# A change to a kernel

A Trainium2 kernel in Tile for eight cores. Each change is traced through the code before it is run; then its result is given, and at the end why.

## The inputs

From the reference program:

~~~python
D_MODEL = 2048
BATCH = 1
SEQ = 512
DEPTH = 1
PLE_DIM = 256
MIX_WIDTH = D_MODEL
LRU_WIDTH = MIX_WIDTH // 2
LRU_BLOCKS = 16
LRU_BLOCK_DIM = LRU_WIDTH // LRU_BLOCKS
CONV_WIDTH = 4
LRU_C = 8.0
HEAD_DIM = 64
N_HEADS = (MIX_WIDTH - LRU_WIDTH) // HEAD_DIM
N_KV = 4
HEADS_PER_KV = N_HEADS // N_KV
KV_W = N_KV * HEAD_DIM
CMP_LEN = 32
CMP_STRIDE = 16
CMP_HIDDEN = 256
SEL_BLOCK = 64
N_SELECT = 16
N_LOCAL_FORCED = 2
WINDOW = 512
Q_BLOCK = 128
SEL_Q_CHUNK = 32
N_BUCKETS = 32
MAX_DISTANCE = 128
D_FF = 4 * D_MODEL
NORM_EPS = 1e-6
NEG_INF = -1e30
FORCE_SCORE = 1e4
IN_SIZES = (LRU_WIDTH, LRU_WIDTH, N_HEADS * HEAD_DIM, KV_W, KV_W, KV_W, KV_W, KV_W, KV_W, 3 * N_HEADS)
IN_DIM = sum(IN_SIZES)
SPLIT_POINTS = tuple(int(v) for v in np.cumsum(IN_SIZES)[:-1])
kernel_name = "hymba_rglru_nsa_hybrid_layer"
~~~

The reference program's inputs, by name, type and shape, before any split over the cores:

~~~text
x: bfloat16 [1, 512, 2048]
p: bfloat16 [1, 1, 512, 256]
norm_mix_pre: bfloat16 [1, 2048]
norm_mix_post: bfloat16 [1, 2048]
norm_mlp_pre: bfloat16 [1, 2048]
norm_mlp_post: bfloat16 [1, 2048]
w_in: bfloat16 [1, 2048, 4656]
conv_w: bfloat16 [1, 4, 1024]
conv_b: bfloat16 [1, 1024]
lru_wa: bfloat16 [1, 16, 64, 64]
lru_ba: bfloat16 [1, 16, 64]
lru_wx: bfloat16 [1, 16, 64, 64]
lru_bx: bfloat16 [1, 16, 64]
lru_lambda: bfloat16 [1, 1024]
cmp_pe_k: bfloat16 [1, 32, 64]
cmp_w1_k: bfloat16 [1, 2048, 256]
cmp_w2_k: bfloat16 [1, 256, 64]
cmp_pe_v: bfloat16 [1, 32, 64]
cmp_w1_v: bfloat16 [1, 2048, 256]
cmp_w2_v: bfloat16 [1, 256, 64]
rel_bias: bfloat16 [32, 16]
gnorm_lru: bfloat16 [1, 1024]
gnorm_nsa: bfloat16 [1, 1024]
w_out: bfloat16 [1, 2048, 2048]
mlp_w1: bfloat16 [1, 2048, 8192]
mlp_w2: bfloat16 [1, 8192, 2048]
ple_gate: bfloat16 [1, 2048, 2048]
ple_proj: bfloat16 [1, 256, 2048]
~~~

## The kernel

This version passes the check below. Parts that the changes do not touch are left out, as marked.

~~~python
import math
import numpy as np
import ml_dtypes
import concourse.bass as bass
import concourse.tile as tile
from concourse.libnrt import PhysicalAddress, get_dma_mask_from_physical, logical_to_physical_core_id
from concourse import mybir
BF = mybir.dt.bfloat16
I32 = mybir.dt.int32
ET = mybir.EngineType
F32 = mybir.dt.float32
ALU = mybir.AluOpType
AF = mybir.ActivationFunctionType
AX = mybir.AxisListType
S = 512
D = 2048
KT = 16
NB = 32
EPS = 1e-6
NEG = -1e30
GC = 0.7978845608028654
RADIX = 16
NREV = 992
# ... lines 24 to 45 left out
def _bucket(n):
    if n < 16:
        return n
    v = 16 + int(math.log(n / 16.0) / math.log(8.0) * 16)
    return min(v, 31)
def _onehot_col(dist):
    col = np.zeros(33, np.float32)
    if dist < 0:
        col[32] = 1.0
        return col
    b = _bucket(dist)
    col[b] += 1.0
    col[31] -= 1.0
    return col
# ... lines 60 to 76 left out
def kernel(tc, ins, outs):
    nc = tc.nc
    V, A, G, T_, SP = nc.vector, nc.scalar, nc.gpsimd, nc.tensor, nc.sync
# ... lines 80 to 88 left out
    NV = 383 + NREV
    vec_d = nc.dram_tensor("vec_scratch", [2, NV], BF)
    from contextlib import ExitStack
    es = ExitStack()
    with es:
        def pool(name, bufs=1):
            return es.enter_context(tc.sbuf_pool(name=name, bufs=bufs))
        cst = pool("cst")
        R1, R2, R3, R4, R5, R6 = (pool(f"R{i}") for i in range(1, 7))
        wk = pool("wk")
        rot = pool("rot", 2)
        psA = es.enter_context(tc.psum_pool(name="psA", bufs=2))
        psS = es.enter_context(tc.psum_pool(name="psS", bufs=4))
        psO = es.enter_context(tc.psum_pool(name="psO", bufs=2))
        es.enter_context(tc.manual_schedule(engines={ET.PE, ET.Activation, ET.DVE, ET.Pool, ET.SP}))
        def mm(shape, name="mm"):
            return psA.tile(shape, F32, tag="mm", name=name)
        def after(dma, ins):
            tc.add_manual_dep(dma.ins, ins.ins.name,
                              mybir.DependencyInfo(mybir.DependencyClass.Sync, mybir.DependencyReason.DATA),
                              reason="load order")
        xst = [R1.tile([128, 4, 512], BF, offset=4096 * i, name=f"xst{i}") for i in range(4)]
        xT = [R1.tile([128, 4, S], BF, offset=16384 + 4096 * i, name=f"xT{i}") for i in range(4)]
        wu = [R2.tile([128, 8, 128], BF, offset=2048 * i, name=f"wu{i}") for i in range(2)]
        wgz = [R2.tile([128, 8, 128], BF, offset=4096 + 2048 * i, name=f"wgz{i}") for i in range(2)]
        cols = [("a", 256, 128), ("q", 384, 128), ("v", 640, 70)]
        wz = {}
        for nm, o, w in cols:
            wz[nm] = R2.tile([128, KT, w], BF, offset=o * KT * 2, name="wz_" + nm)
        cw1 = R2.tile([128, 32, 256], BF, offset=24832, name="cw1")
        oh = R3.tile([33, NV], BF, offset=0, name="oh")
        vrow = R3.tile([2, NV], BF, offset=2752, name="vrow")
        pst = cst.tile([128, 4, 256], BF, name="pst")
        wout = R6.tile([128, KT, 256], BF, offset=0, name="wout")
        wproj = cst.tile([128, 2, 256], BF, name="wproj")
        yl = R5.tile([128, 8, S], BF, offset=0, name="yl")
        yn = [R5.tile([128, 8, 256], BF, offset=8192 + 4096 * i, name=f"yn{i}") for i in range(2)]
        perm = cst.tile([128, 3, 128], BF, name="perm")
        ident, jrev, pswap = perm[:, 0, :], perm[:, 1, :], perm[:, 2, :]
        cf = cst.tile([128, 2], F32, name="cf")
        ones_f = cst.tile([128, 128], BF, name="ones_f")
        ones_b = cst.tile([128, 1], BF, name="ones_b")
        vst = cst.tile([32, 128], BF, name="vst")
        tab = cst.tile([33, 2], BF, name="tab")
        wab = cst.tile([128, 2, 128], BF, name="wab")
        qz = wk.tile([128, 4, S], BF, name="qz")
        vst0 = cst.tile([16, 128], BF, name="vst0")
        vst1 = cst.tile([3, 128], BF, name="vst1")
        hn = cst.tile([128, 4], F32, name="hn")
        vtok = wk.tile([128, 2, 4, 65], BF, name="vtok")
        V.memset(vtok[:], 1.0)
        vcs = wk.tile([32, 65], BF, name="vcs")
# ... lines 141 to 146 left out
        up = wk.tile([128, S + 3], F32, name="up")
        V.memset(up[:, 0:3], 0.0)
        kcT = wk.tile([128, 31], BF, name="kcT")
        V.memset(kcT[:], 0.0)
        sel = cst.tile([128, 2, 32], BF, name="sel")
        kS = wk.tile([128, S], BF, name="kS")
        kW = wk.tile([128, S], BF, name="kW")
# ... lines 154 to 156 left out
        def ld(out_, in_, us, dep=None):
            d = SP.dma_start(out=out_, in_=in_)
            tot = 0.0
            for prev, u in reversed(inflight):
                if tot >= 2.5:
                    after(d, prev)
                    break
                tot += u
            inflight.append((d, us))
            if dep is not None:
                after(d, dep)
            return d
        def ldw(nm, dst0, col, w):
            ld(wz[nm][:, :, dst0:dst0 + w], win[:, :, bass.ds(col, w)], 2.9 if w == 128 else 1.4)
        wabst = cst.tile([128, 2, 64], BF, name="wabst")
        pest = cst.tile([32, 128], BF, name="pest")
# ... lines 173 to 183 left out
        G.dma_start(out=vst[4:5, :], in_=ins["conv_b"][:, :])
        G.dma_start(out=vst[7:8, :], in_=ins["lru_lambda"][:, :])
        G.dma_start(out=vst[5:6, :], in_=ins["lru_ba"][0].rearrange("(o a) b -> o (a b)", o=1))
        G.dma_start(out=vst[6:7, :], in_=ins["lru_bx"][0].rearrange("(o a) b -> o (a b)", o=1))
        for j, nm in enumerate(("lru_wa", "lru_wx")):
            G.dma_start(out=wabst[:, j, :], in_=ins[nm][0].rearrange("b i j -> (b i) j"))
        G.dma_start(out=vst[8:9, :], in_=ins["gnorm_lru"][:, :])
        G.dma_start(out=pest[:, 0:64], in_=ins["cmp_pe_v"][0])
        G.dma_start(out=pest[:, 64:128], in_=ins["cmp_pe_k"][0])
        G.dma_start(out=vst1[0:1, :], in_=ins["gnorm_nsa"][:, :])
        G.dma_start(out=vst1[1:3, :], in_=ins["norm_mlp_pre"][0].rearrange("(a b) -> a b", b=128))
        G.dma_start(out=cf[:], in_=f_d[:, :])
        G.memset(qz[:], 0.0)
        G.memset(kS[64:128], 0.0)
        G.memset(kW[0:64], 0.0)
# ... lines 199 to 201 left out
        c16 = cst.tile([128, 1], F32, name="c16")
        G.memset(c16[:], 0.0625)
        G.tensor_copy(sel[:], ident[:, 0:2].unsqueeze(2).to_broadcast([128, 2, 32]))
        ldw("a", 0, grp * 64 + 3584 - par * 256, 64)
        ldw("a", 64, grp * 64 + 3072 + par * 1024, 64)
# ... lines 207 to 215 left out
        cw2 = cst.tile([128, 2, 2, 64], BF, name="cw2")
# ... lines 217 to 219 left out
        def dram_ap(off, dims):
            return bass.AP(tensor=base.tensor, offset=off, ap=dims)
        bz = cst.tile([128, 2, 256], BF, name="bz")
        bc = cst.tile([128, 2, 56], BF, name="bc")
        gpre = cst.tile([128, 16], F32, name="gpre")
        pt = psS.tile([128, 8, 128], BF, tag="s", name="tpv")
        T_.transpose(pt[:, 0, 0:16], vst0[:, :], ident[0:16, 0:16])
        V.tensor_copy(gpre[:], pt[:, 0, 0:16])
        def bias_rows():
            o = 0
            while o < NV:
                n = min(512, NV - o)
                pv = psS.tile([128, S], F32, tag="s", name="pv")
                T_.matmul(pv[0:2, 0:n], tab[:], oh[:, o:o + n], start=True, stop=True)
                A.copy(vrow[:, o:o + n], pv[0:2, 0:n])
                o += n
        ssx = cst.tile([128, 16], F32, name="ssx")
        def u_mm(c, ps, w):
            for kk in range(4):
                k = c * 4 + kk
                T_.matmul(ps[:], w[k // 8][:, k % 8, :], xT[c][:, kk, :], start=(k == 0), stop=(k == KT - 1))
        vec = cst.tile([128, 16], F32, name="vec")
        peT = cst.tile([128, 32], BF, name="peT")
        cvw, cvb = vec[:, 0:4], vec[:, 4:5]
        gl, gn, gmlp = vec[:, 8:9], vec[:, 9:10], vec[:, 10:12]
        lv = cst.tile([128, 8], F32, name="lv")
        bah, bxh, c1h, c1 = lv[:, 0:1], lv[:, 1:2], lv[:, 2:3], lv[:, 3:4]
        def small_vectors():
            pt = psS.tile([128, 8, 128], BF, tag="s", name="tpv2")
            T_.transpose(pt[:, 0, 0:32], vst[:, :], ident[0:32, 0:32])
            V.tensor_copy(vec[:, 0:9], pt[:, 0, 0:9])
            V.tensor_scalar(out=lv[:, 4:5], in0=vec[:, 7:8], scalar1=-1.0, scalar2=None, op0=ALU.mult)
            V.tensor_scalar(out=lv[:, 0:2], in0=vec[:, 5:7], scalar1=0.5, scalar2=None, op0=ALU.mult)
            V.tensor_tensor(out=lv[:, 5:6], in0=lv[:, 4:5], in1=vec[:, 7:8], op=ALU.min)
            for j in range(2):
                for b in range(2):
                    V.tensor_copy(wab[b * 64:(b + 1) * 64, j, b * 64:(b + 1) * 64], wabst[b * 64:(b + 1) * 64, j, :])
        def rstd(dst, src, n, nm):
            sh = list(src.shape)
            v = rot.tile(sh, F32, tag="nv", name=nm + "_v")
            V.tensor_scalar(out=v[:], in0=src, scalar1=1.0 / n, scalar2=EPS, op0=ALU.mult, op1=ALU.add)
            G.tensor_tensor(out=dst, in0=v[:], in1=hn[:, 0:sh[1]], op=ALU.pow)
        def x_stats(c):
            for t in range(4):
                junk = rot.tile([128, 512], BF, tag="junk2", name="junk")
                acc = ssx[:, t * 4 + c:t * 4 + c + 1]
                if t == 3 and c < 3:
                    V.scalar_tensor_tensor(out=junk[:], in0=xst[c][:, t, :], scalar=1.0, in1=xst[c][:, t, :],
                                           op0=ALU.mult, op1=ALU.mult, accum_out=acc)
                else:
                    A.activation(junk[:], xst[c][:, t, :], AF.Square, accum_out=acc)
        def x_trans(c):
            for kk in range(4):
                k = c * 4 + kk
                pt = psS.tile([128, 8, 128], BF, tag="s", name="tpx")
                for t in range(4):
                    T_.transpose(pt[:, t, :], xst[c][:, t, kk * 128:(kk + 1) * 128], ident)
                V.tensor_scalar(out=xT[c][:, kk, :], in0=pt[:, 0:4].rearrange("p a b -> p (a b)"),
                                scalar1=gpre[:, k:k + 1], scalar2=None, op0=ALU.mult)
        s4 = cst.tile([128, 4], F32, name="s4")
        rx = cst.tile([128, 4], F32, name="rx")
        dg = wk.tile([128, 2, 4, 128], BF, name="dg")
        rxp = wk.tile([128, 4], BF, name="rxp")
        rxd = wk.tile([128, 2, 4], F32, name="rxd")
        Rx = cst.tile([128, S], F32, name="Rx")
        wflat = vtok[:].rearrange("p a b c -> p (a b c)")
        def zmm(nm, name, spare=False, ps=None, ks=range(KT)):
            if ps is None:
                ps = psS.tile([128, S], F32, tag="s", name=name) if spare else mm([128, S], name)
            for k in ks:
                T_.matmul(ps[:], wz[nm][:, k, :], xT[k // 4][:, k % 4, :], start=(k == 0), stop=(k == KT - 1))
            return ps
        groups = [list(range(8))]
        def gather(cc, sem, dst, src, pat):
            inc = cc.remote_dma_broadcast_einops(dst, src, remote_sem=sem, repeat=pat)
            cc.wait_inc(sem, inc, acquire=[dst])
        P3 = "R p f -> S p R f"
        def phys(arm, r):
            lc = arm.logical - arm.logical % 8 + r
            return PhysicalAddress.from_phys(logical_to_physical_core_id(lc, arm.node_id_4) % 128, node_id=arm.node_id_4)
        def route(a, b):
            return get_dma_mask_from_physical(a.phys, b.phys)
        def swap(c, sem, buf):
            for arm in tc.SwitchCoreId([ET.Pool], n=256):
                r = arm.logical % 8
                me, peer = phys(arm, r), phys(arm, r ^ 1)
                c.remote_dma(buf[:, r % 2], buf[:, r % 2], remote_sem=sem, pid=peer.pnc, routing_id=peer.rid,
                             dma_engine_mask=route(me, peer))
                c.wait_inc(sem, bin(route(peer, me)).count("1"), acquire=[buf[:]])
        pg = mm([128, S], "pg")
        for _ in range(5):
            T_.matmul(pg[:], wflat[:, 0:128], wflat[:, 0:S], start=True, stop=True)
        x_trans(0); x_stats(0)
        pu = mm([128, S], "pu")
        u_mm(0, pu, wu)
        for _ in range(2):
            T_.matmul(pg[:], wflat[:, 0:128], wflat[:, 0:S], start=True, stop=True)
        x_trans(1); x_stats(1)
        u_mm(1, pu, wu)
# ... lines 319 to 324 left out
        small_vectors()
        A.activation(lv[:, 6:7], lv[:, 5:6], AF.Exp)
        A.activation(lv[:, 7:8], lv[:, 6:7], AF.Ln, bias=1.0)
        bias_rows()
        G.dma_start(out=vec_d[:, :], in_=vrow[:])
        V.tensor_copy(rxp[:], rx[:])
        V.tensor_copy(rxd[:, 0], rxp[:])
        V.tensor_tensor(out=rxd[:, 1], in0=rx[:], in1=rxd[:, 0], op=ALU.subtract)
        for t in range(4):
            for r in range(2):
                V.tensor_scalar(out=dg[:, r, t, :], in0=ident, scalar1=rxd[:, r, t:t + 1], scalar2=None, op0=ALU.mult)
        za = zmm("a", "za", True, ks=range(11))
        pr = psS.tile([128, S], F32, tag="s", name="pr")
        for r in range(2):
            T_.matmul(pr[:], ones_f[:], dg[:, r].rearrange("p a b -> p (a b)"), start=(r == 0), stop=(r == 1))
        A.copy(Rx[:], pr[:])
        zmm("a", "za", ps=za, ks=range(11, KT))
        zs = R4.tile([128, 2, S], BF, offset=0, name="zs")
        vx = wk.tile([128, 2, 4, 64], BF, name="vx")
        kv = es.enter_context(ExitStack())
        ca = kv.enter_context(tc.collective(replica_groups=groups, sems=2, shared_outs=[zs[:], vx[:]], stream="kv"))
        V.tensor_tensor(out=zs[:, bass.ds(vpar, 1), :].rearrange("p a t -> p (a t)"), in0=za[:], in1=Rx[:], op=ALU.mult)
        swap(ca, ca.sems[0], zs)
        u_mm(2, pu, wu); u_mm(3, pu, wu)
        u_mm(2, pg, wgz); u_mm(3, pg, wgz)
        A.dma_start(out=bz[:], in_=dram_ap(0, [[1, 128], [NV, 2], [1, 256]]))
        for a in range(8):
            A.dma_start(out=bc[a * 16:(a + 1) * 16, :, 0:55], in_=dram_ap(383 + a, [[62, 16], [NV, 2], [1, 55]]))
        pt = psS.tile([128, 8, 128], BF, tag="s", name="tpv3")
        T_.transpose(pt[:, 0, 0:32], pest[:, :], ident[0:32, 0:32])
        T_.transpose(pt[:, 1, 0:3], vst1[:, :], ident[0:3, 0:3])
        V.tensor_tensor(out=up[:, 3:], in0=pu[:], in1=Rx[:], op=ALU.mult)
        xc = R1.tile([128, S], F32, offset=2048, name="xc")
        V.tensor_scalar(out=xc[:], in0=up[:, 3:], scalar1=cvw[:, 3:4], scalar2=cvb, op0=ALU.mult, op1=ALU.add)
        V.scalar_tensor_tensor(out=lv[:, 5:6], in0=lv[:, 4:5], scalar=0.0, in1=lv[:, 7:8], op0=ALU.max, op1=ALU.add)
        for j in range(3):
            V.scalar_tensor_tensor(out=xc[:], in0=up[:, j:j + S], scalar=cvw[:, j:j + 1], in1=xc[:],
                                   op0=ALU.mult, op1=ALU.add)
        xcb = wk.tile([128, S], BF, name="xcb")
        V.tensor_copy(xcb[:], xc[:])
        pq = zmm("q", "pq", True, ks=range(6))
        p_r = psS.tile([128, S], F32, tag="s", name="p_r")
        T_.matmul(p_r[:], wab[:, 0, :], xcb[:], start=True, stop=True)
        p_i = psS.tile([128, S], F32, tag="s", name="p_i")
        T_.matmul(p_i[:], wab[:, 1, :], xcb[:], start=True, stop=True)
        zmm("q", "pq", ps=pq, ks=range(6, KT))
        V.tensor_scalar(out=lv[:, 2:3], in0=lv[:, 5:6], scalar1=-4.0, scalar2=None, op0=ALU.mult)
        V.tensor_scalar(out=lv[:, 3:4], in0=lv[:, 5:6], scalar1=-8.0, scalar2=None, op0=ALU.mult)
        V.tensor_copy(peT[:], pt[:, 0, 0:32])
        V.tensor_copy(vec[:, 9:12], pt[:, 1, 0:3])
        gz = R1.tile([128, S], F32, offset=4096, name="gz")
        V.tensor_tensor(out=gz[:], in0=pg[:], in1=Rx[:], op=ALU.mult)
        tcb = wk.tile([128, S], BF, name="tcb")
        lo, hi = slice(0, 64), slice(64, 128)
        def pick(dst, ps_, odd):
            V.tensor_copy(dst[ps_, :], zs[ps_, odd, :])
        pick(tcb, lo, 1); pick(tcb, hi, 0)
        blk = wk.tile([128, 32, 31], BF, name="blk")
        tview = bass.AP(tensor=tcb[:].tensor, offset=tcb[:].offset, ap=[list(tcb[:].ap[0]), [1, 32], [16, 31]])
        V.tensor_tensor(out=blk[:], in0=tview, in1=peT[:].unsqueeze(2).to_broadcast([128, 32, 31]), op=ALU.add)
        tr = R1.tile([128, S], F32, offset=6144, name="tr")
        A.activation(tr[:], p_r[:], AF.Tanh, scale=0.5, bias=bah)
        ti = R1.tile([128, S], F32, offset=8192, name="ti")
        A.activation(ti[:], p_i[:], AF.Tanh, scale=0.5, bias=bxh)
        g2 = R1.tile([128, S], F32, offset=10240, name="g2")
        A.activation(g2[:], gz[:], AF.Square)
        la = R1.tile([128, S], F32, offset=12288, name="la")
        A.activation(la[:], tr[:], AF.Exp, scale=c1h, bias=c1h)
        A.activation(tr[:], tr[:], AF.Exp, scale=c1, bias=c1)
        qsb = wk.tile([128, S], BF, name="qsb")
        V.scalar_tensor_tensor(out=qsb[:], in0=pq[:], scalar=0.125, in1=Rx[:], op0=ALU.mult, op1=ALU.mult)
        pick(kS, lo, 0); pick(kW, hi, 1)
        V.tensor_copy(qz[0:64, 2, :], qsb[0:64, :])
        V.tensor_copy(qz[64:128, 1, :], qsb[64:128, :])
        V.tensor_scalar(out=tr[:], in0=tr[:], scalar1=1.0 - 2.0 ** -24, scalar2=-1.0, op0=ALU.min, op1=ALU.mult)
        V.scalar_tensor_tensor(out=ti[:], in0=ti[:], scalar=1.0, in1=xc[:], op0=ALU.add, op1=ALU.mult)
        sg = wk.tile([128, 4, 6], F32, name="sg")
        rxh = wk.tile([128, 4], F32, name="rxh")
        V.tensor_scalar(out=rxh[:], in0=rx[:], scalar1=0.5, scalar2=None, op0=ALU.mult)
        pvs = {}
        def v_mm(t):
            pv = psS.tile([128, S], F32, tag="s", name="pvt")
            pvs[t] = pv
            for k in range(KT):
                T_.matmul(pv[:, 0:70], xT[k // 4][:, k % 4, t * 128:(t + 1) * 128], wz["v"][:, k, :],
                          start=(k == 0), stop=(k == KT - 1))
        def v_ev(t):
            pv = pvs[t]
            V.tensor_scalar(out=vx[:, bass.ds(vpar, 1), t, :].rearrange("p a d -> p (a d)"), in0=pv[:, 0:64],
                            scalar1=rx[:, t:t + 1], scalar2=None, op0=ALU.mult)
            V.tensor_scalar(out=sg[:, t, :], in0=pv[:, 64:70], scalar1=rxh[:, t:t + 1], scalar2=None, op0=ALU.mult)
        hcb = wk.tile([128, 2, 2, 31], BF, name="hcb")
        phk = mm([128, 2, 31], "phk")
        phv = mm([128, 2, 31], "phv")
        def cmp_hidden():
            for m in range(2):
                for l in range(32):
                    T_.matmul(phk[:, m, :], cw1[64:128, l, m * 128:(m + 1) * 128], blk[64:128, l, :],
                              start=(l == 0), stop=(l == 31))
                    T_.matmul(phv[:, m, :], cw1[0:64, l, m * 128:(m + 1) * 128], blk[0:64, l, :],
                              start=(l == 0), stop=(l == 31))
        pqs = psS.tile([128, S], F32, tag="s", name="pqs")
        T_.matmul(pqs[:], pswap, qsb[:], start=True, stop=True)
        A.copy(qz[0:64, 3, :], pqs[0:64, :])
        A.copy(qz[64:128, 0, :], pqs[64:128, :])
        cmp_hidden()
        V.tensor_scalar(out=g2[:], in0=g2[:], scalar1=0.044715, scalar2=1.0, op0=ALU.mult, op1=ALU.add)
        V.tensor_tensor(out=g2[:], in0=g2[:], in1=gz[:], op=ALU.mult)
        A.activation(g2[:], g2[:], AF.Tanh, scale=GC)
        A.activation(tr[:], tr[:], AF.Sqrt, scale=0.0625, bias=c16[:])
        G.tensor_tensor(out=ti[:], in0=ti[:], in1=tr[:], op=ALU.mult)
        for t in range(4):
            v_mm(t)
        for t in range(4):
            v_ev(t)
        swap(ca, ca.sems[1], vx)
        kv.close()
        A.activation(sg[:], sg[:], AF.Tanh)
        V.scalar_tensor_tensor(out=gz[:], in0=g2[:], scalar=1.0, in1=gz[:], op0=ALU.add, op1=ALU.mult)
        ylo = wk.tile([128, S], BF, name="ylo")
        hg = [R4.tile([128, 8, 2, 256], BF, offset=8192 * i, name=f"hg{i}") for i in range(2)]
        cc1 = es.enter_context(ExitStack())
        ssl = cst.tile([128, 8, 4], F32, name="ssl")
        ssn = [cst.tile([128, 8, 2], F32, name=f"ssn{i}") for i in range(2)]
        sso = [cst.tile([128, 8, 2], F32, name=f"sso{i}") for i in range(2)]
        ssh = [cst.tile([128, 8, 2], F32, name=f"ssh{i}") for i in range(2)]
        cc = cc1.enter_context(tc.collective(
            replica_groups=groups, sems=10,
            shared_outs=[t[:] for t in [yl, ssl, *yn, *ssn, *sso, *hg]]))
        semi = iter(cc.sems)
        ylg = wk.tile([128, S], BF, name="ylg")
        nmx = [R1.tile([128, 128], BF, offset=29696 + 256 * t, name=f"nmx{t}") for t in range(4)]
        mTc = [R1.tile([128, 256], BF, offset=30720 + 512 * i, name=f"mTc{i}") for i in range(2)]
        for m_ in (*nmx, *mTc):
            G.memset(m_[:], 0.0)
        V.tensor_tensor_scan(tr[:], la[:], ti[:], 0.0, ALU.mult, ALU.add)
        G.tensor_tensor(out=ylo[:], in0=tr[:], in1=gz[:], op=ALU.mult)
        G.tensor_tensor(out=ylg[:], in0=ylo[:], in1=gl.to_broadcast([128, S]), op=ALU.mult)
        gather(cc, next(semi), yl[:], ylg[:], P3)
        ysq = wk.tile([128, S], BF, name="ysq")
        wo_v = ins["w_out"][0].rearrange("(k p) c -> p k c", p=128)
        ld(pst[:], ins["p"][0, 0].rearrange("(t p) c -> p t c", p=128), 0.8)
        ld(wproj[:], ins["ple_proj"][0].rearrange("(k p) c -> p k c", p=128), 0.4)
        ld(wout[:, 0:8], wo_v[:, 0:8], 1.6)
        ld(wout[:, 8:16], wo_v[:, 8:16], 1.6)
        xo = cst.tile([128, 4, 256], BF, name="xo")
        ld(xo[:], xv[:, :, bass.ds(pid * 256, 256)], 0.8)
        gp = cst.tile([128, 2, 256], BF, name="gp")
        for j, nm in enumerate(("norm_mix_post", "norm_mlp_post")):
            ld(gp[:, j], ins[nm][0:1, :].to_broadcast([128, 256]), 0.2)
        w1v = ins["mlp_w1"][0].rearrange("(k p) c -> p k c", p=128)
        w1c = [R3.tile([128, KT, 256], BF, offset=8192 * i, name=f"w1c{i}") for i in range(4)]
        def ld_w1(i, dep=None):
            for hh in range(2):
                ld(w1c[i][:, 8 * hh:8 * hh + 8], w1v[:, 8 * hh:8 * hh + 8, i * 256:(i + 1) * 256], 1.6, dep)
        ld_w1(0)
        ld_w1(1)
        def ld_w2(lo, hi, dep):
            for i in range(lo, hi):
                if i < 8:
                    ld(w2[i][:], w2v[:, 8 * i:8 * i + 8], 1.6, dep)
                else:
                    ld(wg[:, 8 * (i - 8):8 * (i - 7)], wgv[:, 8 * (i - 8):8 * (i - 7)], 1.6, dep)
        w2 = [R2.tile([128, 8, 256], BF, offset=4096 * i, name=f"w2_{i}") for i in range(8)]
        wg = R2.tile([128, KT, 256], BF, offset=32768, name="wg")
        w2v = ins["mlp_w2"][0].rearrange("(k p) c -> p k c", p=128)
        wgv = ins["ple_gate"][0].rearrange("(k p) c -> p k c", p=128)
        h1 = wk.tile([128, 2, 2, 31], F32, name="h1")
        h2_ = wk.tile([128, 2, 2, 31], F32, name="h2c")
        def cmp_act():
            V.tensor_copy(h1[:, 0], phk[:])
            V.tensor_copy(h1[:, 1], phv[:])
            V.tensor_tensor(out=h2_[:], in0=h1[:], in1=h1[:], op=ALU.mult)
            V.tensor_scalar(out=h2_[:], in0=h2_[:], scalar1=0.044715, scalar2=1.0, op0=ALU.mult, op1=ALU.add)
            V.tensor_tensor(out=h2_[:], in0=h2_[:], in1=h1[:], op=ALU.mult)
            A.activation(h2_[:], h2_[:], AF.Tanh, scale=GC)
        def cmp_fin():
            pkc = mm([128, 2, 64], "pkc")
            for m in range(2):
                T_.matmul(pkc[0:64, 0, 0:31], cw2[:, 0, m, :], hcb[:, 0, m, :], start=(m == 0), stop=(m == 1))
            for m in range(2):
                T_.matmul(pkc[0:31, 1, :], hcb[:, 1, m, :], cw2[:, 1, m, :], start=(m == 0), stop=(m == 1))
            V.tensor_scalar(out=kcT[0:64, :], in0=pkc[0:64, 0, 0:31], scalar1=0.5, scalar2=None, op0=ALU.mult)
            V.tensor_scalar(out=vcs[0:31, 0:64], in0=pkc[0:31, 1, :], scalar1=0.5, scalar2=None, op0=ALU.mult)
        def lru_sq():
            psq = psS.tile([128, S], F32, tag="s", name="psq")
            for t in range(4):
                T_.matmul(psq[:, t:t + 1], ysq[:, t * 128:(t + 1) * 128], ones_b[:], start=True, stop=True)
            sslo = cst.tile([128, 4], F32, name="sslo")
            V.tensor_copy(sslo[:], psq[:, 0:4])
            gather(cc, next(semi), ssl[:], sslo[:], P3)
        pTa = [[R1.tile([128, 384], BF, offset=16384 + 768 * j, name=f"pTa0_{j}") for j in range(4)],
               [R1.tile([128, 896], BF, offset=20480 + 1792 * j, name=f"pTa1_{j}") for j in range(4)]]
        pTc = [R1.tile([32, 2, 256], BF, offset=27648 + 1024 * i, name=f"pTc{i}") for i in range(2)]
        nmc = [cst.tile([128, 4], BF, name=f"nmc{i}") for i in range(2)]
        po = {}
        PJ = (1, 3, 0, 2)
        def qs(j, lo, hi):
            return qz[:, PJ.index(j), lo * 128:hi * 128]
        def keys(j):
            return (kS, kW)[j % 2]
        def scores(t, gs=None, later=None):
            n = (t + 1) * 128
            per = (4, 2, 1, 1)[t]
            for g0 in (range(0, 4, per) if gs is None else gs):
                ps = psS.tile([128, per, 512 // per], F32, tag="s", name="ps")
                for g in range(per):
                    j = PJ[g0 + g]
                    T_.matmul(ps[:, g, 0:n], qs(j, t, t + 1), keys(j)[:, 0:n], start=True, stop=False)
                    w = min(n, 256)
                    T_.matmul(ps[:, g, n - w:n], jrev, bz[:, j // 2, 256 - w:256], start=False, stop=True)
                def red(g0=g0, ps=ps):
                    V.tensor_reduce(nmx[t][:].rearrange("p (g c) -> p g c", c=32)[:, g0:g0 + per, 0], ps[:, :, 0:n], axis=AX.X, op=ALU.max, negate=True)
                if later is None:
                    red()
                else:
                    later.append(red)
        def max_rows(half):
            pt = psS.tile([128, 8, 128], BF, tag="s", name="tpm")
            for i in range(2):
                T_.transpose(pt[:, i, :], nmx[half * 2 + i][:], ident)
            for p in (2, 0, 3, 1):
                r = slice(32 * p, 32 * p + 1)
                V.tensor_copy(qz[r, p, half * 256:half * 256 + 256], pt[r, 0:2, :].rearrange("p a b -> p (a b)"))
        def probs(half, j):
            h = j // 2
            dst = pTa[half][j]
            lo = half * 2
            for b0 in range(0, lo + 2, 2):
                ps = psS.tile([128, S], F32, tag="s", name="pst")
                o = 0
                for b in (b0, b0 + 1):
                    f = max(b, lo)
                    w = (lo + 2 - f) * 128
                    bq = [q for q in range(f, lo + 2) if q - b in (0, 1)]
                    T_.matmul(ps[:, o:o + w], keys(j)[:, b * 128:(b + 1) * 128], qs(j, f, lo + 2), start=True, stop=not bq)
                    for q in bq:
                        d = 128 if q == b else 0
# ... lines 563 to 566 left out
        def pv(half, j):
            h, a = j // 2, j % 2
            for i in range(2):
                t = half * 2 + i
                if t not in po:
                    po[t] = psO.tile([128, 6, 65], F32, tag="o", name="po")
# ... lines 573 to 579 left out
        def cmp_scores(half, later=None):
            ps = psS.tile([128, 4, 128], F32, tag="s", name="psc")
# ... lines 582 to 587 left out
            def red():
                V.tensor_reduce(nmc[half][:], ps[:, :, 0:31], axis=AX.X, op=ALU.max, negate=True)
# ... lines 590 to 593 left out
        def cmp_rows(half):
            pt = psS.tile([128, 8, 128], BF, tag="s", name="tpmc")
            for i in range(2):
                T_.transpose(pt[0:2, i, :], nmc[half][:, 2 * i:2 * i + 2], ident)
            V.tensor_copy(mTc[half][0:2], pt[0:2, 0:2, :].rearrange("p a b -> p (a b)"))
        def cmp_probs(half):
            lo = half * 2
            ps = psS.tile([128, 2, 256], F32, tag="s", name="pstc")
            for h in range(2):
                T_.matmul(ps[0:31, h, :], kcT[:], qs(2 * h, lo, lo + 2), start=True, stop=False)
                for i in range(2):
                    c0 = 8 * (3 - lo - i)
                    T_.matmul(ps[0:31, h, i * 128:(i + 1) * 128], bc[:, h, c0:c0 + 31], jrev, start=False, stop=False)
                T_.matmul(ps[0:31, h, :], sel[:, h, 0:31], mTc[half][:], start=False, stop=True)
            A.activation(pTc[half][0:31], ps[0:31], AF.Exp)
        def cmp_pv(half):
            for i in range(2):
                t = half * 2 + i
                for h in range(2):
                    T_.matmul(po[t][:, h * 3, :], pTc[half][0:31, h, i * 128:(i + 1) * 128], vcs[0:31, :], start=True, stop=True)
        pT = R1.tile([128, 2, S], BF, offset=14336, name="pT")
        ppj = cst.tile([128, 4, 256], BF, name="ppj")
        def p_proj():
            for k in range(2):
                pt = psA.tile([128, 8, 128], BF, tag="mm", name="tpp")
                for t in range(4):
                    T_.transpose(pt[:, t, :], pst[:, t, k * 128:(k + 1) * 128], ident)
                A.copy(pT[:, k, :], pt[:, 0:4].rearrange("p a b -> p (a b)"))
            yield
            for t in range(4):
                pp = psS.tile([128, 256], F32, tag="s", name="pp")
                for k in range(2):
                    T_.matmul(pp[:], pT[:, k, t * 128:(t + 1) * 128], wproj[:, k, :], start=(k == 0), stop=(k == 1))
                A.activation(ppj[:, t, :], pp[:], AF.Copy, scale=0.5)
                yield
        ssno = [cst.tile([128, 2], F32, name=f"ssno{i}") for i in range(2)]
        ssoo = [cst.tile([128, 2], F32, name=f"ssoo{i}") for i in range(2)]
        ssho = [cst.tile([128, 2], F32, name=f"ssho{i}") for i in range(2)]
        ynT = [cst.tile([128, 256], BF, name=f"ynT{i}") for i in range(2)]
        ytbs, yts = {}, {}
        last = {}
        def norm(half):
            ts = (half * 2, half * 2 + 1)
            cf6 = rot.tile([128, 2, 6], F32, tag="cf6", name="cf6")
            yt = R1.tile([128, 2, 128], F32, offset=2048 + 1024 * half, name="yt")
            yw = R1.tile([128, 2, 6, 64], F32, offset=4096 + 3072 * half, name="yw")
            ytb = rot.tile([128, 2, 128], BF, tag="ytb", name="ytb")
            ytbs[half] = ytb
            yts[half] = yt
            for i, t in enumerate(ts):
                V.reciprocal(cf6[:, i, :], po[t][:, :, 64])
            V.tensor_tensor(out=cf6[:], in0=cf6[:], in1=sg[:, ts[0]:ts[0] + 2, :], op=ALU.mult)
            for i, t in enumerate(ts):
                V.tensor_tensor(out=yw[:, i], in0=po[t][:, :, 0:64], in1=cf6[:, i].unsqueeze(2).to_broadcast([128, 6, 64]), op=ALU.mult)
            w3 = yw[:].rearrange("p i (h a) d -> p (i h) a d", a=3)
            yv = yt[:].rearrange("p i (h d) -> p (i h) d", h=2)
            V.tensor_tensor(out=yv, in0=w3[:, :, 0], in1=w3[:, :, 1], op=ALU.add)
            V.tensor_tensor(out=ytb[:].rearrange("p i (h d) -> p (i h) d", h=2), in0=yv, in1=w3[:, :, 2], op=ALU.add)
        def send_yn(half):
            ptn = psS.tile([128, 8, 128], BF, tag="s", name="tpn")
            for i in range(2):
                T_.transpose(ptn[:, i, :], ytbs[half][:, i], ident)
            last["yn", half] = V.tensor_scalar(out=ynT[half][:], in0=ptn[:, 0:2].rearrange("p a b -> p (a b)"), scalar1=gn, scalar2=None, op0=ALU.mult)
            gather(cc, next(semi), yn[half][:], ynT[half][:], P3)
            for i in range(2):
                A.activation(yts[half][:, i], ytbs[half][:, i], AF.Square, accum_out=ssno[half][:, i:i + 1])
            gather(cc, next(semi), ssn[half][:], ssno[half][:], P3)
        rl = cst.tile([128, 4], F32, name="rl")
        sl4 = cst.tile([128, 4], F32, name="sl4")
        hres = cst.tile([128, 4, 256], F32, name="hres")
        def outproj(half):
            o = rot.tile([128, 2, 256], F32, tag="o", name="o")
            pls = []
            for i in range(2):
# ... lines 668 to 670 left out
                for k in range(8):
                    T_.matmul(pl[:, 0, :], yl[:, k, t * 128:(t + 1) * 128], wout[:, k, :], start=(k == 0), stop=(k == 7))
            yield
            for i in range(2):
                t = half * 2 + i
                A.activation(o[:, i, :], pls[i][:, 0, :], AF.Copy, scale=rl[:, t:t + 1])
            yield
            rn = rot.tile([128, 2], F32, tag="rn", name="rn")
            sn2 = rot.tile([128, 2], F32, tag="sn2", name="sn2")
            V.reduce_sum(sn2[:], ssn[half][:].rearrange("p r t -> p t r"), axis=AX.X)
            rstd(rn[:], sn2[:], 1024, f"rn{half}")
            for i in range(2):
                pn = mm([128, 2, 256], "pn")
                for k in range(8):
                    T_.matmul(pn[:, 0, :], yn[half][:, k, i * 128:(i + 1) * 128], wout[:, 8 + k, :], start=(k == 0), stop=(k == 7))
                V.scalar_tensor_tensor(out=o[:, i, :], in0=pn[:, 0, :], scalar=rn[:, i:i + 1], in1=o[:, i, :], op0=ALU.mult, op1=ALU.add)
                junk = rot.tile([128, 256], BF, tag="junk2", name="junk2")
                A.activation(junk[:], o[:, i, :], AF.Square, accum_out=ssoo[half][:, i:i + 1])
                if i == 0:
                    yield
            gather(cc, next(semi), sso[half][:], ssoo[half][:], P3)
            yield
            so2 = rot.tile([128, 2], F32, tag="so2", name="so2")
            ro = rot.tile([128, 2], F32, tag="ro", name="ro")
            V.reduce_sum(so2[:], sso[half][:].rearrange("p r t -> p t r"), axis=AX.X)
            rstd(ro[:], so2[:], D, f"ro{half}")
            hgT = cst.tile([128, 2, 256], BF, name=f"hgT{half}")
# ... lines 698 to 701 left out
            for i in range(2):
                hb = rot.tile([128, 256], BF, tag="hb", name="hb")
                V.tensor_tensor(out=hb[:], in0=o[:, i, :], in1=xo[:, half * 2 + i, :], op=ALU.add)
                hbs.append(hb)
            yield
            pt = psS.tile([128, 2, 2, 128], BF, tag="s", name="tph")
# ... lines 708 to 710 left out
            for m in range(2):
                last[half] = V.tensor_scalar(out=hgT[:, m, :], in0=pt[:, m].rearrange("p a b -> p (a b)"), scalar1=gmlp[:, m:m + 1], scalar2=None, op0=ALU.mult)
            gather(cc, next(semi), hg[half][:].rearrange("p r m t -> p r (m t)"), hgT[:].rearrange("p m t -> p (m t)"), P3)
            yield
            for i in range(2):
                t = half * 2 + i
                V.tensor_tensor(out=hres[:, t, :], in0=o[:, i, :], in1=xo[:, t, :], op=ALU.add)
                junk = rot.tile([128, 256], BF, tag="junk2", name="junk2")
                A.activation(junk[:], hres[:, t, :], AF.Square, accum_out=ssho[half][:, i:i + 1])
            yield
        def adv(g, n=1):
            for _ in range(n):
                next(g, None)
        pj = p_proj()
        cmp_act()
        scores(0)
        V.tensor_copy(vtok[:, :, :, 0:64], vx[:])
        V.scalar_tensor_tensor(out=hcb[:], in0=h2_[:], scalar=1.0, in1=h1[:], op0=ALU.add, op1=ALU.mult)
        scores(1)
        cmp_fin()
        A.activation(ysq[:], ylo[:], AF.Square)
        red0 = []
        scores(2, (0,), red0)
        max_rows(0)
        adv(pj)
        cmp_scores(0)
# ... lines 737 to 739 left out
        probs(0, 1); pv(0, 0)
        V.tensor_scalar(out=sg[:], in0=sg[:], scalar1=0.5, scalar2=0.5, op0=ALU.mult, op1=ALU.add)
        V.tensor_scalar(out=sg[:, 0, :].rearrange("p (r a) -> p r a", r=2)[:, :, 0],
                        in0=sg[:, 0, :].rearrange("p (r a) -> p r a", r=2)[:, :, 0],
                        scalar1=cf[:, 0:1], scalar2=None, op0=ALU.mult)
        red0[0]()
        probs(0, 2); pv(0, 1); cmp_probs(0)
        scores(2, (1,))
        probs(0, 3); pv(0, 2); cmp_pv(0)
        scores(2, (2,))
        pv(0, 3)
        red2 = []
        scores(2, (3,), red2)
        cmp_scores(1, red2)
        scores(3, (0,), red2)
        norm(0)
        op0, op1 = outproj(0), outproj(1)
        adv(op0)
        V.reduce_sum(sl4[:], ssl[:].rearrange("p r t -> p t r"), axis=AX.X)
        rstd(rl[:], sl4[:], 1024, "rl")
        send_yn(0)
        adv(op0)
        ld_w1(2, last["yn", 0])
        for r in red2:
            r()
        scores(3, (1, 2, 3))
        adv(op0)
        max_rows(1); cmp_rows(1)
# ... lines 768 to 779 left out
        adv(op0)
        ld_w1(3, last["yn", 1])
        ld_w2(0, 3, last["yn", 1])
        hid = [[R1.tile([128, 8, 2, 256], BF, offset=8192 * i, name=f"hid0_{i}") for i in range(4)], []]
        ho = [R5.tile([128, 4, 512], BF, offset=4096 * i, name=f"ho{i}") for i in range(2)]
        phs = {}
        def up_mm(half, mp, ms=(0, 1)):
            if 0 in ms:
                phs[half, mp] = mm([128, 2, 256], "ph")
            ph = phs[half, mp]
            for m in ms:
                for k in range(KT):
                    T_.matmul(ph[:, m, :], w1c[mp][:, k, m * 128:(m + 1) * 128], hg[half][:, k // 2, k % 2, :],
                              start=(k == 0), stop=(k == KT - 1))
        def up_ev(half, mp):
            rl_ = rot.tile([128, 512], BF, tag="relu", name="rl_")
            A.activation(rl_[:], phs[half, mp][:].rearrange("p a b -> p (a b)"), AF.Relu)
            last["up", half, mp] = V.tensor_tensor(out=ho[half][:, mp], in0=rl_[:], in1=rl_[:], op=ALU.mult)
        def mlp_up(half, mp):
            up_mm(half, mp)
            up_ev(half, mp)
        def send_hid(c2, sem, half, mp):
            gather(c2, sem, hid[half][mp][:].rearrange("p r m t -> p r (m t)"), ho[half][:, mp], P3)
        mlp_up(0, 0)
        ld_w2(3, 10, last["up", 0, 0])
# ... lines 805 to 812 left out
        up_ev(0, 2)
        cc1.close()
        with tc.collective(replica_groups=groups, sems=6, shared_outs=[t[:] for t in [*hid[0], *ssh]], stream="hid0") as c2:
            for mp in range(3):
                send_hid(c2, c2.sems[mp], 0, mp)
            adv(op1)
            mlp_up(0, 3)
            send_hid(c2, c2.sems[3], 0, 3)
            for h in range(2):
                gather(c2, c2.sems[4 + h], ssh[h][:], ssho[h][:], P3)
        for mp in range(4):
            mlp_up(1, mp)
            hid[1].append(R3.tile([128, 8, 2, 256], BF, offset=8192 * mp, name=f"hid1_{mp}"))
        with tc.collective(replica_groups=groups, sems=4, shared_outs=[t[:] for t in hid[1]], stream="hid1") as c2:
            for mp in range(4):
                send_hid(c2, c2.sems[mp], 1, mp)
        h2g = [R4.tile([128, 8, 2, 128], BF, offset=4096 * i, name=f"h2g{i}") for i in range(4)]
        ssf = [cst.tile([128, 8, 1], F32, name=f"ssf{i}") for i in range(4)]
        ssfo = [cst.tile([128, 1], F32, name=f"ssfo{i}") for i in range(4)]
        outr = [(R5 if t < 2 else R6).tile([128, 8, 256], BF, offset=(8192 if t < 2 else 0) + 4096 * (t % 2), name=f"outr{t}")
                for t in range(4)]
        c3 = es.enter_context(tc.collective(replica_groups=groups, sems=12,
                                            shared_outs=[t[:] for t in [*h2g, *ssf, *outr]], stream="post"))
        sem3 = iter(c3.sems)
        h2 = hres
        rh = cst.tile([128, 4], F32, name="rh")
        fs = {}
        def rh_calc(half):
            sh2 = rot.tile([128, 2], F32, tag="sh2", name="sh2")
            V.reduce_sum(sh2[:], ssh[half][:].rearrange("p r t -> p t r"), axis=AX.X)
            V.tensor_scalar(out=sh2[:], in0=sh2[:], scalar1=1.0 / D, scalar2=EPS, op0=ALU.mult, op1=ALU.add)
            V.reciprocal(rh[:, 2 * half:2 * half + 2], sh2[:])
        def down(t):
# ... lines 846 to 852 left out
            f = rot.tile([128, 256], F32, tag="f", name="f")
            fs[t] = f
            A.activation(f[:], pf[:], AF.Copy, scale=rh[:, t:t + 1])
            junk = rot.tile([128, 256], BF, tag="junk2", name="junk2")
# ... lines 857 to 860 left out
        def post_a(t):
            f = fs[t]
            sf = rot.tile([128, 1], F32, tag="sf", name="sf")
            rf = rot.tile([128, 1], F32, tag="rf", name="rf")
            V.reduce_sum(sf[:], ssf[t][:].rearrange("p r t -> p (r t)"), axis=AX.X)
            rstd(rf[:], sf[:], D, f"rf{t}")
            if t == 3:
                V.tensor_tensor(out=obs[0][:], in0=obs[0][:], in1=ppj[:, 0, :], op=ALU.mult)
            V.scalar_tensor_tensor(out=f[:], in0=f[:], scalar=rf[:], in1=gp[:, 1, :], op0=ALU.mult, op1=ALU.mult)
            hb = rot.tile([128, 256], BF, tag="hb", name="hb2")
            V.tensor_tensor(out=hb[:], in0=f[:], in1=hres[:, t, :], op=ALU.add)
            hbp[t] = hb
        def post_b(t):
            f, hb = fs[t], hbp[t]
            h2T = rot.tile([128, 2, 128], BF, tag="h2T", name="h2T")
            pt = psS.tile([128, 8, 128], BF, tag="s", name="tph2")
            for m in range(2):
                T_.transpose(pt[:, m, :], hb[:, m * 128:(m + 1) * 128], ident)
            V.tensor_copy(h2T[:], pt[:, 0:2, :])
            gather(c3, next(sem3), h2g[t][:].rearrange("p r m t -> p r (m t)"), h2T[:].rearrange("p m t -> p (m t)"), P3)
            if t < 3:
                res(t)
        def res(t):
            V.tensor_tensor(out=h2[:, t, :], in0=fs[t][:], in1=hres[:, t, :], op=ALU.add)
            V.tensor_tensor(out=h2[:, t, :], in0=h2[:, t, :], in1=ppj[:, t, :], op=ALU.add)
        def ple_a(t):
            pgt = psS.tile([128, 256], F32, tag="s", name="pgt")
            for k in range(KT):
                T_.matmul(pgt[:], h2g[t][:, k // 2, k % 2, :], wg[:, k, :], start=(k == 0), stop=(k == KT - 1))
            th = rot.tile([128, 256], F32, tag="th", name="th")
            obs[t] = th
            A.activation(th[:], pgt[:], AF.Tanh, scale=0.5)
        def ple_b(t):
            th = obs[t]
            if t:
                V.tensor_tensor(out=th[:], in0=th[:], in1=ppj[:, t, :], op=ALU.mult)
            ob = cst.tile([128, 256], BF, name=f"ob{t}")
            V.tensor_tensor(out=ob[:], in0=th[:], in1=h2[:, t, :], op=ALU.add)
            A.copy(outr[t][:, 0, :], ob[:])
            obf[t] = ob
# ... lines 901 to 932 left out
~~~

## The check

Each version is built for the chip and then run in the instruction-level simulator with its race detector on. The run must end, and the outputs must be finite and agree with the reference within bounds. A version can fail by a data race, a semaphore race, a deadlock, NaN or inf, wrong values, a read of memory that it has not written, or a refusal by the build. The simulator fills memory that was never written with NaN and refuses most reads of bytes that still belong to an earlier tile. Tile gives a tile its slot at its first write; tiles of one tag take their slots in the order in which the code first writes them, while other ready work may be reordered; a deadlock over slots is found when the kernel is built.

## Change 1, to the kernel above

~~~diff
--- before.py
+++ after.py
@@ -309,6 +309,10 @@
         pg = mm([128, S], "pg")
         for _ in range(5):
             T_.matmul(pg[:], wflat[:, 0:128], wflat[:, 0:S], start=True, stop=True)
+        zs = R4.tile([128, 2, S], BF, offset=0, name="zs")
+        vx = wk.tile([128, 2, 4, 64], BF, name="vx")
+        kv = es.enter_context(ExitStack())
+        ca = kv.enter_context(tc.collective(replica_groups=groups, sems=2, shared_outs=[zs[:], vx[:]], stream="kv"))
         x_trans(0); x_stats(0)
         pu = mm([128, S], "pu")
         u_mm(0, pu, wu)
@@ -338,11 +342,8 @@
         for r in range(2):
             T_.matmul(pr[:], ones_f[:], dg[:, r].rearrange("p a b -> p (a b)"), start=(r == 0), stop=(r == 1))
         A.copy(Rx[:], pr[:])
+        A.activation(lv[:, 6:7], lv[:, 5:6], AF.Tanh)
         zmm("a", "za", ps=za, ks=range(11, KT))
-        zs = R4.tile([128, 2, S], BF, offset=0, name="zs")
-        vx = wk.tile([128, 2, 4, 64], BF, name="vx")
-        kv = es.enter_context(ExitStack())
-        ca = kv.enter_context(tc.collective(replica_groups=groups, sems=2, shared_outs=[zs[:], vx[:]], stream="kv"))
         V.tensor_tensor(out=zs[:, bass.ds(vpar, 1), :].rearrange("p a t -> p (a t)"), in0=za[:], in1=Rx[:], op=ALU.mult)
         swap(ca, ca.sems[0], zs)
         u_mm(2, pu, wu); u_mm(3, pu, wu)
@@ -393,10 +394,15 @@
         A.activation(tr[:], tr[:], AF.Exp, scale=c1, bias=c1)
         qsb = wk.tile([128, S], BF, name="qsb")
         V.scalar_tensor_tensor(out=qsb[:], in0=pq[:], scalar=0.125, in1=Rx[:], op0=ALU.mult, op1=ALU.mult)
+        pqs = psS.tile([128, S], F32, tag="s", name="pqs")
+        T_.matmul(pqs[:], pswap, qsb[:], start=True, stop=True)
         pick(kS, lo, 0); pick(kW, hi, 1)
         V.tensor_copy(qz[0:64, 2, :], qsb[0:64, :])
         V.tensor_copy(qz[64:128, 1, :], qsb[64:128, :])
         V.tensor_scalar(out=tr[:], in0=tr[:], scalar1=1.0 - 2.0 ** -24, scalar2=-1.0, op0=ALU.min, op1=ALU.mult)
+        A.activation(tr[:], tr[:], AF.Sqrt, scale=0.0625, bias=c16[:])
+        V.tensor_copy(qz[0:64, 3, :], pqs[0:64, :])
+        V.tensor_copy(qz[64:128, 0, :], pqs[64:128, :])
         V.scalar_tensor_tensor(out=ti[:], in0=ti[:], scalar=1.0, in1=xc[:], op0=ALU.add, op1=ALU.mult)
         sg = wk.tile([128, 4, 6], F32, name="sg")
         rxh = wk.tile([128, 4], F32, name="rxh")
@@ -423,24 +429,12 @@
                               start=(l == 0), stop=(l == 31))
                     T_.matmul(phv[:, m, :], cw1[0:64, l, m * 128:(m + 1) * 128], blk[0:64, l, :],
                               start=(l == 0), stop=(l == 31))
-        pqs = psS.tile([128, S], F32, tag="s", name="pqs")
-        T_.matmul(pqs[:], pswap, qsb[:], start=True, stop=True)
-        A.copy(qz[0:64, 3, :], pqs[0:64, :])
-        A.copy(qz[64:128, 0, :], pqs[64:128, :])
         cmp_hidden()
         V.tensor_scalar(out=g2[:], in0=g2[:], scalar1=0.044715, scalar2=1.0, op0=ALU.mult, op1=ALU.add)
         V.tensor_tensor(out=g2[:], in0=g2[:], in1=gz[:], op=ALU.mult)
         A.activation(g2[:], g2[:], AF.Tanh, scale=GC)
-        A.activation(tr[:], tr[:], AF.Sqrt, scale=0.0625, bias=c16[:])
+        V.scalar_tensor_tensor(out=gz[:], in0=g2[:], scalar=1.0, in1=gz[:], op0=ALU.add, op1=ALU.mult)
         G.tensor_tensor(out=ti[:], in0=ti[:], in1=tr[:], op=ALU.mult)
-        for t in range(4):
-            v_mm(t)
-        for t in range(4):
-            v_ev(t)
-        swap(ca, ca.sems[1], vx)
-        kv.close()
-        A.activation(sg[:], sg[:], AF.Tanh)
-        V.scalar_tensor_tensor(out=gz[:], in0=g2[:], scalar=1.0, in1=gz[:], op0=ALU.add, op1=ALU.mult)
         ylo = wk.tile([128, S], BF, name="ylo")
         hg = [R4.tile([128, 8, 2, 256], BF, offset=8192 * i, name=f"hg{i}") for i in range(2)]
         cc1 = es.enter_context(ExitStack())
@@ -448,19 +442,11 @@
         ssn = [cst.tile([128, 8, 2], F32, name=f"ssn{i}") for i in range(2)]
         sso = [cst.tile([128, 8, 2], F32, name=f"sso{i}") for i in range(2)]
         ssh = [cst.tile([128, 8, 2], F32, name=f"ssh{i}") for i in range(2)]
-        cc = cc1.enter_context(tc.collective(
-            replica_groups=groups, sems=10,
-            shared_outs=[t[:] for t in [yl, ssl, *yn, *ssn, *sso, *hg]]))
-        semi = iter(cc.sems)
         ylg = wk.tile([128, S], BF, name="ylg")
         nmx = [R1.tile([128, 128], BF, offset=29696 + 256 * t, name=f"nmx{t}") for t in range(4)]
         mTc = [R1.tile([128, 256], BF, offset=30720 + 512 * i, name=f"mTc{i}") for i in range(2)]
         for m_ in (*nmx, *mTc):
             G.memset(m_[:], 0.0)
-        V.tensor_tensor_scan(tr[:], la[:], ti[:], 0.0, ALU.mult, ALU.add)
-        G.tensor_tensor(out=ylo[:], in0=tr[:], in1=gz[:], op=ALU.mult)
-        G.tensor_tensor(out=ylg[:], in0=ylo[:], in1=gl.to_broadcast([128, S]), op=ALU.mult)
-        gather(cc, next(semi), yl[:], ylg[:], P3)
         ysq = wk.tile([128, S], BF, name="ysq")
         wo_v = ins["w_out"][0].rearrange("(k p) c -> p k c", p=128)
         ld(pst[:], ins["p"][0, 0].rearrange("(t p) c -> p t c", p=128), 0.8)
@@ -724,10 +710,25 @@
         pj = p_proj()
         cmp_act()
         scores(0)
+        v_mm(0); v_mm(1)
+        V.scalar_tensor_tensor(out=hcb[:], in0=h2_[:], scalar=1.0, in1=h1[:], op0=ALU.add, op1=ALU.mult)
+        v_ev(0); v_ev(1)
+        cmp_fin()
+        scores(1)
+        v_mm(2); v_mm(3)
+        v_ev(2); v_ev(3)
+        swap(ca, ca.sems[1], vx)
+        kv.close()
+        A.activation(sg[:], sg[:], AF.Tanh)
+        cc = cc1.enter_context(tc.collective(
+            replica_groups=groups, sems=10,
+            shared_outs=[t[:] for t in [yl, ssl, *yn, *ssn, *sso, *hg]]))
+        semi = iter(cc.sems)
+        V.tensor_tensor_scan(tr[:], la[:], ti[:], 0.0, ALU.mult, ALU.add)
+        G.tensor_tensor(out=ylo[:], in0=tr[:], in1=gz[:], op=ALU.mult)
+        G.tensor_tensor(out=ylg[:], in0=ylo[:], in1=gl.to_broadcast([128, S]), op=ALU.mult)
+        gather(cc, next(semi), yl[:], ylg[:], P3)
         V.tensor_copy(vtok[:, :, :, 0:64], vx[:])
-        V.scalar_tensor_tensor(out=hcb[:], in0=h2_[:], scalar=1.0, in1=h1[:], op0=ALU.add, op1=ALU.mult)
-        scores(1)
-        cmp_fin()
         A.activation(ysq[:], ylo[:], AF.Square)
         red0 = []
         scores(2, (0,), red0)
~~~

### Trace

1. The diff, hunk by hunk.
- Hunk 1: creation of `zs` (R4 offset 0), `vx` (wk), `kv` and the collective `ca` (2 semaphores) moves ahead of `x_trans(0)`.
- Hunk 2: those lines leave their old place; a ScalarE Tanh of `lv[:, 5:6]` into `lv[:, 6:7]` is added after `A.copy(Rx...)`.
- Hunk 3: the `pqs` tile (psS, tag "s") and its matmul move up behind `qsb`; the Sqrt on `tr` moves up; the two `qz` copies out of `pqs` go from ScalarE to VectorE.
- Hunk 4: the old `pqs` lines, the Sqrt, the `v_mm`/`v_ev` loops, `swap(ca, ca.sems[1], vx)`, `kv.close()` and the `sg` Tanh go away; the `gz` product moves ahead of the `ti` product.
- Hunk 5: opening `cc`, `semi`, the scan, `ylo`, `ylg` and the first gather go away. The `nmx`/`mTc` tiles (R1) and their memsets stay.
- Hunk 6: after `scores(0)` come `v_mm(0)`, `v_mm(1)`, `hcb`, `v_ev(0)`, `v_ev(1)`, `cmp_fin()`, `scores(1)`, `v_mm(2)`, `v_mm(3)`, their `v_ev`, the vx swap, the close, `cc` and the LRU tail.

2. Does the early `ca` expose wrong bytes? `zs` is R4 offset 0, 2*512*2 = 2048 bytes; the printed tiles that share it, `hg` and later `h2g`, come later. Its local half is written by the `za` product before `swap(ca, ca.sems[0], zs)`, as before. `vx` is written by `v_ev` before its swap. The printed lines show no earlier user of these bytes, and nothing here fails.

3. Does the added Tanh clobber a live value? Column 6 is written by `A.activation(lv[:, 6:7], lv[:, 5:6], AF.Exp)` and read by the Ln into column 7. Both precede the Tanh on the same engine, with Tile tracking the dependency. Later lines read columns 0 to 5 and 7 only. Column 5 was written in `small_vectors` as the min of two values. No printed line reads column 6 afterwards, so the value is simply discarded.

4. Is `pqs` safe at its new place? Tag "s" has 4 slots and the neighbouring order is `tpv3`, `pq`, `p_r`, `p_i`, `pqs`. The fifth needs one of the four slots; the readers of `tpv3`, `V.tensor_copy(peT[:], ...)` and `V.tensor_copy(vec[:, 9:12], ...)`, stand earlier on VectorE. TensorE has only `zmm("q", ...)` and the two gate matmuls ahead, so the two VectorE copies can be met. They read PSUM partitions 0 to 63 and 64 to 127 and write bf16 into SBUF on the same partitions; the Trainium skill's PSUM page gives VectorE PSUM reads of any dtype. This closes.

5. Sqrt of `tr`: its input is the VectorE `min`/`mult` line directly above, and `c16` is set early by `G.memset(c16[:], 0.0625)`. `G.tensor_tensor(out=ti...)` still follows. `gz` now takes `g2` after the Tanh with scale `GC`, which is the line above it. Both keep their values.

6. Names: `cc` and `semi` are used inside `lru_sq`, `send_yn` and `outproj`, which read them when called. Printed calls of `send_yn` and `outproj` come after hunk 6, so the names exist by then.

7. Now the moved reads of `v_mm` against tiles that stayed. `v_mm(t)` reads `xT[k // 4][:, k % 4, t * 128:(t + 1) * 128]` for k = 0 to 15. First trip k = 0 reads `xT[0]`; a middle trip k = 8 reads `xT[2]`; k = 12 to 15 read `xT[3]`.
`xT[3]` lies in R1 at 16384 + 3*4096 = 28672, with 4*512*2 = 4096 bytes, so it occupies 28672 to 32768.
`nmx[t]` lies in R1 at 29696 + 256*t with 256 bytes each: 29696 to 30720. `mTc` lies at 30720 to 31744.
All six tiles therefore sit inside `xT[3]`: `nmx` covers exactly its kk = 1 row (k = 13), `mTc` its kk = 2 row (k = 14).

8. Question: who comes first? Before the change, all four `v_mm` preceded `for m_ in (*nmx, *mTc): G.memset(m_[:], 0.0)`, so `xT[3]` had its last reader by then. After the change the memsets stand in the code ahead of all `v_mm`, and those still read `xT[3]`. Tile releases a tile only after all its accessors, so `xT[3]` is released after `v_mm(3)`. `nmx[0]` takes its place at its first write, the GpSimd memset. That memset must therefore wait for `v_mm(3)` on TensorE.

9. Can `v_mm(3)` run without that memset? `tc.manual_schedule` names PE, Activation, DVE, Pool and SP, so the written order on each of these engines is taken as kept.
- TensorE after `cmp_hidden()`: `scores(0)`, `v_mm(0)`, `v_mm(1)`, `cmp_fin()`, `scores(1)`, `v_mm(2)`, `v_mm(3)`.
- VectorE: `cmp_act` work, then the `red()` of `scores(0)`, then `hcb`, `v_ev(0)`, `v_ev(1)`.

`scores(0)` has per = 4, so one trip with g0 = 0 and `later` None, and `red()` is issued at once: `V.tensor_reduce(nmx[t][:]...[:, g0:g0 + per, 0], ...)` with t = 0. It writes columns of `nmx[0]` that the memset also writes, so it waits for the memset.
`cmp_fin()` starts with `T_.matmul(pkc[0:64, 0, 0:31], cw2[:, 0, m, :], hcb[:, 0, m, :], ...)`, which needs `hcb` from VectorE, queued behind that reduction.

10. The chain: memset of `nmx[0]` waits for the release of `xT[3]`; that waits for `v_mm(3)`; it stands behind `cmp_fin()` on TensorE; that waits for `hcb`; it stands behind `red()` of `scores(0)` on VectorE; that waits for the memset. This is a cycle. `tc.manual_schedule` keeps the written order on all of these engines, so no engine steps around it.

11. Could slots loosen it? No psS count matters: `scores(0)`, `v_mm(0)` and `v_mm(1)` take three tag-"s" tiles, and the block at `cmp_fin` comes from `hcb`. Even with `cmp_fin` aside, `scores(1)` also takes tiles (per = 2, two trips), with three already held pending VectorE, so the fifth tile would wait for VectorE too. A second route closes the same cycle.

12. Would the memset instead run early and spoil `xT[3]`? That would need `xT[3]` to be given up while readers remain, which contradicts a release that depends on all accessors. Zeros in rows k = 13 and 14 would otherwise give wrong `vx`, so that reading fails too, only differently.

13. Remaining places: the `wz["v"]` bytes in R2 are 20480 to 22720; the `w2` loads that cover them are issued by `ld_w2` far later with a dependency, after `v_mm`. `pTa` also overlaps `xT`, but its first writes are in `probs`, after `v_mm(3)`. The first `gather` follows `ylg`. None of these adds a fault.

14. Weighing: the certain fault is the cycle between the `nmx` memsets kept in place and the `v_mm` reads of `xT[3]` moved behind them. It is a wait over tile space and should be found while the kernel is being built. An overwritten-tile read or wrong values would follow only if release ignored later readers. The forecast is a deadlock.

Verdict before the run: it deadlocks (chance of passing: 4 in 100).

### Result

The version deadlocked.

~~~text
concourse.bass_interp.DeadlockException: Deadlock detected!
Tile nmx0_1225 (needed by I-1231, InstMemset from kernel.py::449) is waiting for a slot of tag 'offset=29696 bytes=256 bufs=1 align_bytes=32' of pool 'R1' (bufs=1); live tiles on the bytes of that tag's free slots: xT3_143.
If tiles on the same bytes must be live at the same time, give one of them other bytes, for example with offset= or a larger ring window.
Core 0, ins I-1232, InstMemset from kernel.py::449 deadlocked waiting for instruction I-1231, InstMemset from kernel.py::449 to start in instruction I-1232
Core 0, ins I-1233, InstMemset from kernel.py::449 deadlocked waiting for instruction I-1232, InstMemset from kernel.py::449 to start in instruction I-1233
Core 0, ins I-1306, InstTensorReduce from kernel.py::523 deadlocked waiting for instruction I-1231, InstMemset from kernel.py::449 to complete in instruction I-1306
Core 0, ins I-1341, InstTensorScalarPtr from kernel.py::714 deadlocked waiting for instruction I-1306, InstTensorReduce from kernel.py::523 to start in instruction I-1341
Core 0, ins I-1342, InstTensorScalarPtr from kernel.py::419 deadlocked waiting for instruction I-1341, InstTensorScalarPtr from kernel.py::714 to start in instruction I-1342
Core 0, ins I-1343, InstTensorScalarPtr from kernel.py::421 deadlocked waiting for instruction I-1342, InstTensorScalarPtr from kernel.py::419 to start in instruction I-1343
Core 0, ins I-1344, InstTensorScalarPtr from kernel.py::419 deadlocked waiting for ins
~~~

## Trying a fix

Step 10 found this cycle: `nmx0_1225` at 29696 waits, by memset I-1231, for `xT3_143`, still to be read by `v_mm`; reduction I-1306 waits for I-1231. `nmx` and `mTc` need bytes outside `xT[3]`; R1's first 2048 suffice, likely free after `xst[0]`.

~~~diff
--- before.py
+++ after.py
@@ -444,6 +444,6 @@
         ssh = [cst.tile([128, 8, 2], F32, name=f"ssh{i}") for i in range(2)]
         ylg = wk.tile([128, S], BF, name="ylg")
-        nmx = [R1.tile([128, 128], BF, offset=29696 + 256 * t, name=f"nmx{t}") for t in range(4)]
-        mTc = [R1.tile([128, 256], BF, offset=30720 + 512 * i, name=f"mTc{i}") for i in range(2)]
+        nmx = [R1.tile([128, 128], BF, offset=256 * t, name=f"nmx{t}") for t in range(4)]
+        mTc = [R1.tile([128, 256], BF, offset=1024 + 512 * i, name=f"mTc{i}") for i in range(2)]
         for m_ in (*nmx, *mTc):
             G.memset(m_[:], 0.0)
~~~

The six tiles fill R1 bytes 0 to 2048 exactly, below `xc` and `yt`. Their memsets then wait only for the early readers of `xst[0]`, so the reductions and `hcb` can proceed. `hid[0][0]` takes the bytes after the last `nmx` and `mTc` reads. The risks are a left-out tile at R1 offset 0 and a fault of the early `ca` that the deadlock hid; both look smaller than the chance of a pass. Chance of passing: 80 in 100.

The patched version passed the check.

The run confirms that moving the tiles off `xT[3]` cures the cycle; the patched version was not run on a chip. It also bears out the guess, about left-out lines, that R1 bytes 0 to 2048 are free in time. The forecast's "wait only for the early readers of `xst[0]`" holds for space alone: the memsets also stand behind `G.tensor_tensor(out=ti[:], ...)`. No part of the change is given up.

## Why change 1 failed

The deciding rule, from the message and Tile's slot rules, is that a tile gets its bytes at its first write, once the earlier tile on them is released, which is after all its accessors.

In the passing kernel all four `v_mm` calls preceded the memsets, so nothing that those reads needed could stand behind a memset.

On a chip. The build stops while the instructions are being ordered, so no program exists and nothing reaches a chip.

The trace in hindsight. Steps 7 to 10 decided it, by the right cause. In step 4 the sentence that begins "They read PSUM partitions 0 to 63" fits only the two `qz` copies out of `pqs`; the `peT` and `vec` copies named just before it read all 128 partitions, and `vec` is F32.

The message also settles step 12: the memset was held back and did not run early. The TensorE part of step 10 lies beyond the printed message, but follows from the code.

Step 11's second route, the fifth tag-"s" tile, also depends on the blocked reduction. The patched version keeps that slot pattern and passes, because its reduction can run. Step 6 rests on printed calls only; a call of `lru_sq` is not printed.

To carry over. When the last readers of a tile are moved later in a hand-ordered kernel, list every tile placed on the same bytes whose first write now precedes those readers, and check whether a reader, or anything ahead of it in its engine's queue, waits for that write, directly or through other engines.
